# A change to a kernel

A Trainium2 kernel in Tile for eight cores. Each change is traced through the code before it is run; then its result is given, and at the end why.

## The inputs

From the reference program:

~~~python
D_MODEL = 1024
BATCH = 1
SEQ = 256
DEPTH = 1
CHUNK = 64
N_META = 16
EPS = 1e-6
DN_HEADS = 8
DN_HEAD_DIM = 128
DN_QK = DN_HEADS * DN_HEAD_DIM
DN_V = DN_HEADS * DN_HEAD_DIM
CONV_WIDTH = 4
GLA_HEADS = 4
GLA_KEY_DIM = 128
GLA_VAL_DIM = 256
GLA_QK = GLA_HEADS * GLA_KEY_DIM
GLA_V = GLA_HEADS * GLA_VAL_DIM
GLA_RANK = 16
GLA_TAU = 16.0
N_GROUPS = 8
EXPERTS_PER_GROUP = 8
N_EXPERTS = N_GROUPS * EXPERTS_PER_GROUP
TOP_K = 2
D_EXPERT = 512
MOE_BLOCK = 256
IN_SPLITS = (DN_QK, DN_QK, DN_V, DN_V, DN_HEADS, DN_HEADS,
             GLA_QK, GLA_QK, GLA_V, GLA_V, GLA_RANK, D_MODEL, D_MODEL)
D_IN = sum(IN_SPLITS)
kernel_name = 'streaming_hybrid_deltanet_gla_hmoe'
_drawn_inputs = setup_float32
def setup_float32(seed: int = 0) -> dict:
    key = jax.random.key(0)
    ks = jax.random.split(key, 24)
    def nrm(k, shape, scale):
        return jax.random.normal(k, shape, jnp.float32) * scale
    def gain(k, shape):
        return 1.0 + 0.05 * jax.random.normal(k, shape, jnp.float32)
    dt = jnp.exp(jax.random.uniform(ks[5], (DEPTH, DN_HEADS), jnp.float32,
                                    minval=float(np.log(1e-3)), maxval=float(np.log(1e-1))))
    return {
        'x': nrm(ks[0], (BATCH, SEQ, D_MODEL), 1.0),
        'meta_tokens': nrm(ks[1], (N_META, D_MODEL), 1.0),
        'norm_mix': gain(ks[2], (DEPTH, D_MODEL)),
        'w_in': nrm(ks[3], (DEPTH, D_MODEL, D_IN), D_MODEL ** -0.5),
        'conv_dn': nrm(ks[4], (DEPTH, CONV_WIDTH, DN_QK * 2 + DN_V), CONV_WIDTH ** -0.5),
        'a_log': jnp.log(jax.random.uniform(ks[6], (DEPTH, DN_HEADS), jnp.float32, minval=1.0, maxval=16.0)),
        'dt_bias': dt + jnp.log(-jnp.expm1(-dt)),
        'norm_head_dn': gain(ks[7], (DEPTH, DN_HEAD_DIM)),
        'w_proj_dn': nrm(ks[8], (DEPTH, DN_V, D_MODEL), DN_V ** -0.5),
        'w_alpha': nrm(ks[9], (DEPTH, GLA_RANK, GLA_QK), GLA_RANK ** -0.5),
        'b_alpha': nrm(ks[10], (DEPTH, GLA_QK), 0.1),
        'norm_head_gla': gain(ks[11], (DEPTH, GLA_VAL_DIM)),
        'w_proj_gla': nrm(ks[12], (DEPTH, GLA_V, D_MODEL), GLA_V ** -0.5),
        'w_out': nrm(ks[13], (DEPTH, D_MODEL, D_MODEL), D_MODEL ** -0.5),
        'norm_ffn': gain(ks[14], (DEPTH, D_MODEL)),
        'w_group': nrm(ks[15], (DEPTH, D_MODEL, N_GROUPS), D_MODEL ** -0.5),
        'b_group': nrm(ks[16], (DEPTH, N_GROUPS), 0.01),
        'w_router': nrm(ks[17], (DEPTH, D_MODEL, N_EXPERTS), D_MODEL ** -0.5),
        'b_router': nrm(ks[18], (DEPTH, N_EXPERTS), 0.01),
        'w1': nrm(ks[19], (DEPTH, N_EXPERTS, D_MODEL, D_EXPERT), D_MODEL ** -0.5),
        'w3': nrm(ks[20], (DEPTH, N_EXPERTS, D_MODEL, D_EXPERT), D_MODEL ** -0.5),
        'w2': nrm(ks[21], (DEPTH, N_EXPERTS, D_EXPERT, D_MODEL), D_EXPERT ** -0.5),
        'norm_final': gain(ks[22], (D_MODEL,)),
    }
def setup_float32(seed=0):
    import zlib
    import numpy as np
    out = dict(_drawn_inputs(seed))
    spreads = {}
    factors = {'b_group': 5.026, 'b_router': 13.187, 'norm_head_gla': 2.69}
    for name, (base, spread) in spreads.items():
        noise = np.random.default_rng([zlib.crc32(name.encode()), seed]).standard_normal(out[name].shape)
        drawn = base * np.exp(spread * noise) if base else spread * noise
        out[name] = __import__('jax').numpy.asarray(drawn.astype(out[name].dtype))
    for name, factor in factors.items():
        out[name] = (out[name] * factor).astype(out[name].dtype)
    return out
def setup_inputs():
    return {k: jnp.asarray(v).astype(jnp.bfloat16) for k, v in setup_float32(0).items()}
~~~

## The kernel

This version passes the check below. Parts that the changes do not touch are left out, as marked.

~~~python
import numpy as np
from concourse import bass, mybir
F32 = mybir.dt.float32
BF = mybir.dt.bfloat16
HF = mybir.dt.float16
U32 = mybir.dt.uint32
I32 = mybir.dt.int32
AF = mybir.ActivationFunctionType
OP = mybir.AluOpType
AX = mybir.AxisListType
ALLC = ("core_a", "core_b", "hbm")
D = 1024
EPS = 1e-6
CAP = 64
GROUPS = [list(range(8))]
DUMP = None
def input_shard_spec():
    return {
        "a_log": (None, ALLC),
        "dt_bias": (None, ALLC),
        "w_alpha": (None, None, ("core_a", "core_b")),
        "b_alpha": (None, ("core_a", "core_b")),
# ... lines 23 to 32 left out
ARENA_BYTES = 194 * 1024
class Arena:
    def __init__(self, pool, size):
        self.pool, self.holes, self.held = pool, [(0, size)], {}
    def tile(self, shape, dt, name, top=False):
        n = mybir.dt.size(dt)
        for d in shape[1:]:
            n *= d
        n = -(-n // 32) * 32
        holes = list(enumerate(self.holes))
        for i, (o, sz) in holes[::-1] if top else holes:
            if sz >= n:
                if top:
                    self.holes[i:i + 1] = [(o, sz - n)] if sz > n else []
                    o = o + sz - n
                else:
                    self.holes[i:i + 1] = [(o + n, sz - n)] if sz > n else []
                t = self.pool.tile(shape, dt, name=name, offset=o)
                assert name not in self.held, name
                self.held[name] = (o, n)
                return t
        raise ValueError("arena full: %s %d %s" % (name, n, self.holes))
    def free(self, *names):
        for nm in names:
            self.holes.append(self.held.pop(nm))
        self.holes.sort()
        merged = []
        for o, n in self.holes:
            if merged and merged[-1][0] + merged[-1][1] == o:
                merged[-1] = (merged[-1][0], merged[-1][1] + n)
            else:
                merged.append((o, n))
        self.holes = merged
    def room(self, n):
        return any(sz >= n for _, sz in self.holes)
def _consts():
    i = np.arange(128)
    J, I = i[:, None], i[None, :]
    x = J ^ I
    lev = np.where(J < I, np.floor(np.log2(np.maximum(x, 1))), -1)
    return {
        "id": J == I,
        "ui": J <= I,
# ... lines 76 to 80 left out
def kernel(tc, ins, outs):
# ... lines 82 to 84 left out
    V, S, G, T = nc.vector, nc.scalar, nc.gpsimd, nc.tensor
    out = outs[0]
    sq = nc.sync
    L = 272
    OFF = [0, 16, 144]
    NN = [16, 128, 128]
    es = contextlib.ExitStack()
    with es:
        cp = es.enter_context(tc.tile_pool(name="const", bufs=1))
        ps = es.enter_context(tc.tile_pool(name="ps", bufs=7, space=bass.MemoryType.PSUM))
        psy = es.enter_context(tc.tile_pool(name="psy", bufs=1, space=bass.MemoryType.PSUM))
        mp = Arena(es.enter_context(tc.tile_pool(name="arena", bufs=1)), ARENA_BYTES)
        def bank(dt=F32):
            return ps.tile([128, 512 if dt == F32 else 1024], dt, tag="b", name="bk")
        def nosync(inst, *after):
            for a in after:
                tc.add_manual_dep(inst.ins, a.ins.name, mybir.DependencyInfo(mybir.DependencyClass.NoSync, mybir.DependencyReason.DATA), reason="issue order")
            return inst
        x_t = mp.tile([128, 2, D], BF, name="x_t")
        x_m = mp.tile([16, D], BF, name="x_m")
# ... lines 105 to 108 left out
        rwa = cp.tile([20, 128], BF, name="rwa")
        S.dma_start(out=rwa[0:8, :], in_=ins["norm_mix"][0, :].rearrange("(k p) -> k p", p=128))
        cdict = _consts()
        cnames = list(cdict)
        ctab = nc.inline_tensor(np.concatenate([cdict[n].astype(np.float32) for n in cnames], axis=1).astype(ml_dtypes.bfloat16), name="ctab")
        cb = cp.tile([128, len(cnames), 128], BF, name="cb")
# ... lines 115 to 119 left out
        W = {}
        flight = []
        def paced(dma, nq=2, ahead=4):
            end = flight[-1][1] if flight else 0
            done = [d for d, e_ in flight if e_ <= end - ahead]
            if done:
                tc.add_manual_dep(dma.ins, done[-1].ins.name, mybir.DependencyInfo(mybir.DependencyClass.Sync, mybir.DependencyReason.DATA), reason="pacing")
            flight.append((dma, end + nq))
        def late(inst):
            return tc.keep_in_program_order(inst)
        def wload(name, off, n):
            w = mp.tile([128, 8, n], BF, name="w_" + name)
            paced(sq.dma_start(out=w[:], in_=ins["w_in"][0, :, bass.ds(off, n)].rearrange("(k p) c -> p k c", p=128)))
            W[name] = w
# ... lines 134 to 144 left out
        w_pd = mp.tile([128, 8, 128], BF, name="w_pd")
        paced(sq.dma_start(out=w_pd[:], in_=ins["w_proj_dn"][0].rearrange("(k p) c -> p k c", p=128)))
        w_pg = mp.tile([128, 8, 128], BF, name="w_pg")
        paced(sq.dma_start(out=w_pg[:], in_=ins["w_proj_gla"][0].rearrange("(k p) c -> p k c", p=128)))
        w_o = mp.tile([128, 8, 128], BF, name="w_o")
        paced(sq.dma_start(out=w_o[:], in_=ins["w_out"][0].rearrange("(k p) c -> p k c", p=128)))
        x_s = mp.tile([128, 2, 128], BF, name="x_s")
        V.tensor_copy(x_s[:], x_t[:, :, bass.ds(vpid * 128, 128)])
        w_ab = mp.tile([128, 8, 2], BF, name="w_ab")
        w_al = cp.tile([16, 128], BF, name="w_al")
        rwb = cp.tile([12, 128], BF, name="rwb")
        ald = cp.tile([128, 2], BF, name="ald")
        w_r = cp.tile([128, 72], BF, name="w_r")
        b_r = cp.tile([128, 72], BF, name="b_r")
        g_fin = cp.tile([128, 512], BF, name="g_fin")
        pidc = cp.tile([128, 1], F32, name="pidc")
        ranks = nc.inline_tensor(np.arange(8, dtype=np.float32)[:, None], name="ranks")
        w_lr = mp.tile([128, 8, 16], BF, name="w_lr")
        W["lr"] = w_lr
        with nc.allow_non_contiguous_dma(reason="small vectors"):
            for s in range(3):
                G.dma_start(out=rwa[8 + 4 * s:12 + 4 * s, :], in_=ins["conv_dn"][0, :, bass.ds(s * 1024 + gpid * 128, 128)])
# ... lines 167 to 188 left out
        def stream(limit=96, reserve=0, after=None):
            while todo and limit:
                nm, e, q0 = todo[0]
                if (nm, e) not in we:
                    if not mp.room(8192 + reserve):
                        break
                    we[nm, e] = mp.tile([128, 8, 512] if nm != "w2" else [128, 4, D], BF, name="%s_%d" % (nm, e), top=True)
                w = we[nm, e]
                most = {("w2", 7): 1, ("w2", 6): 2}.get((nm, e), 4)
                n = 0
                while n < most and limit and todo and todo[0][:2] == (nm, e):
                    todo.pop(0)
                    n, limit = n + 1, limit - 1
                m = w.shape[1] // 4
                sl_ = slice(q0 * m, (q0 + n) * m)
                dma = sq.dma_start(out=w[:, sl_], in_=ins[nm][0, e].rearrange("(k p) f -> p k f", p=128)[:, sl_])
                if after is not None:
                    tc.add_manual_dep(dma.ins, after.ins.name, mybir.DependencyInfo(mybir.DependencyClass.Sync, mybir.DependencyReason.DATA), reason="behind the exchange")
                    after = None
                nosync(dma, flight[-1][0])
                paced(dma, n)
        stream(40)
        epsc = cp.tile([128, 1], F32, name="epsc")
        V.memset(epsc[:], EPS)
        onesb = cp.tile([128, 128], BF, name="onesb")
        V.memset(onesb[:], 1.0)
        onesf = cp.tile([128, 128], F32, name="onesf")
        V.memset(onesf[:], 1.0)
        idb = Cb["id"]
        idh = cp.tile([128, 128], HF, name="idh")
        V.tensor_copy(idh[:], idb)
        C = {}
        for n in ("id", "ui", "pair"):
            C[n] = cp.tile([128, 128], F32, name="f_" + n)
            V.tensor_copy(C[n][:], Cb[n])
            C[n] = C[n][:]
        lm = cp.tile([128, 7, 128], BF, name="lm")
        usb = cp.tile([128, 128], BF, name="usb")
        V.tensor_scalar(usb[:], Cb["lev"], 0.0, None, OP.is_ge)
        seg = cp.tile([128, L], F32, name="seg")
# ... lines 229 to 231 left out
        qd2 = mp.tile([128, 2, 2, 128], HF, name="qd2")
        V.memset(qd2[:], 0.0)
        iof = cp.tile([128, 64], F32, name="iof")
        G.iota(iof[:], [[1, 64]], base=0, channel_multiplier=0, allow_small_or_imprecise_dtypes=True)
        slot = cp.tile([128, 8], F32, name="slot")
        G.iota(slot[0:64, :], [[CAP, 8]], base=0, channel_multiplier=1, allow_small_or_imprecise_dtypes=True)
        G.iota(slot[64:128, :], [[CAP, 8]], base=0, channel_multiplier=1, allow_small_or_imprecise_dtypes=True)
        S.preload_act_table_set("natural_log_exp_and_others")
        def exp_(o, i, **kw):
            return S.activation(o, i, AF.Exp, **kw)
        def ln1p_(o, i):
            return S.activation(o, i, AF.Ln, bias=1.0)
        def sigmoid_(o, i):
            exp_(o, i, scale=-1.0)
            ln1p_(o, o)
            exp_(o, o, scale=-1.0)
        def rsqrt_(o, i, scale, n=128):
            S.activation(o, i, AF.Ln, scale=scale, bias=epsc[:n, :])
            return exp_(o, o, scale=-0.5)
        XT = [x_m[:, :], x_t[:, 0, :], x_t[:, 1, :]]
        junk = cp.tile([128, D], BF, name="junk")
        hT = mp.tile([128, 8, L], HF, name="hT")
        xn = mp.tile([128, 3, D], HF, name="xn")
        st = mp.tile([128, 3, 2], F32, name="st")
# ... lines 256 to 262 left out
        cola = cp.tile([128, 20], F32, name="cola")
        V.tensor_copy(cola[:], tp[:, 0:20])
        for k in range(8):
# ... lines 266 to 269 left out
            if k % 2:
                V.tensor_scalar(hT[:, k, :], tp[:, 0:L], cola[:, k:k + 1], None, OP.mult)
            else:
                S.activation(hT[:, k, :], tp[:, 0:L], AF.Copy, scale=cola[:, k:k + 1])
        for l in range(7):
            V.tensor_scalar(lm[:, l, :], Cb["levT"], float(l), None, OP.is_equal)
        cwf = cola[:, 8:20].rearrange("p (s j) -> p s j", s=3)
        ENG = mybir.EngineType
        ms = tc.manual_schedule(engines={ENG.PE, ENG.Activation, ENG.DVE, ENG.Pool})
        ms.__enter__()
        def projT(w, m=128, lo=0):
            p = bank()
            for k in range(8):
                T.matmul(p[0:m, 0:L - lo], w[:, k, 0:m], hT[:, k, lo:L], start=(k == 0), stop=(k == 7))
            return p
        def ft(name, n=L, dt=F32):
            return mp.tile([128, n], dt, name=name)
        xc, y, sg, sil, sqq, ri = {}, {}, {}, {}, {}, {}
        for nm in "kqv":
            xc[nm] = ft("xc" + nm, 3 + L)
            V.memset(xc[nm][:, 0:3], 0.0)
            y[nm], sg[nm] = ft("y" + nm), ft("sg" + nm)
            sil[nm] = ft("sil" + nm, L, HF if nm == "v" else F32)
            if nm != "v":
                sqq[nm], ri[nm] = ft("sqq" + nm, L, BF), ft("ri" + nm)
        CS = {"q": 0, "k": 1, "v": 2}
        def evac0(nm, p):
            S.copy(xc[nm][:, 3:], p[:, 0:L])
        def evac1(nm, p):
            S.activation(y[nm][:], p[:, 0:L], AF.Copy, scale=cwf[:, CS[nm], 3:4])
        def conv(nm):
            for j in range(3):
                V.scalar_tensor_tensor(y[nm][:], xc[nm][:, j:j + L], cwf[:, CS[nm], j:j + 1], y[nm][:], OP.mult, OP.add)
        def sig_steps(o, i):
            return [lambda: exp_(o, i, scale=-1.0), lambda: ln1p_(o, o), lambda: exp_(o, o, scale=-1.0)]
        def ssq(nm):
            p = bank()
            T.matmul(p[:, 0:L], onesb[:], sqq[nm][:], start=True, stop=True)
            return p
        ab = mp.tile([128, 3, 2], F32, name="ab")
        V.memset(ab[:], 0.0)
        gcc = mp.tile([128, 3], F32, name="gcc")
        V.memset(gcc[:], 0.0)
        pz, zst = {}, {}
        szr = mp.tile([128, 2, 2, 128], F32, name="szr")
        zr = mp.tile([128, 2, 256], F32, name="zr")
        def zproj(t):
            pz[t] = bank()
            for j, nm in ((0, "z"), (1, "r")):
                for k in range(8):
                    T.matmul(pz[t][:, j * 128:(j + 1) * 128], hT[:, k, OFF[t + 1]:OFF[t + 1] + 128], W[nm][:, k, :], start=(k == 0), stop=(k == 7))
        def zevac(t):
            S.copy(zr[:, t, :], pz[t][:, 0:256])
            th = ft("thz%d" % t, 256)
            zst[t] = sig_steps(th[:], zr[:, t, :]) + [
                lambda: G.tensor_tensor(szr[:, t].rearrange("p a b -> p (a b)"), th[:], zr[:, t, :], OP.mult)]
# ... lines 326 to 349 left out
        aldf = mp.tile([128, 1], F32, name="aldf")
        V.tensor_copy(aldf[:], ald[:, 1:2])
        xa = mp.tile([128, 3], F32, name="xa")
# ... lines 353 to 355 left out
        beta = mp.tile([128, 3], F32, name="beta")
        nea = mp.tile([128, 1], F32, name="nea")
        ax_ = mp.tile([128, 3], F32, name="ax_")
        gg = mp.tile([128, 3], F32, name="gg")
# ... lines 360 to 378 left out
        for t in range(3):
            n = NN[t]
            gb[t] = mp.tile([n, 128], F32, name="gb%d" % t)
# ... lines 382 to 397 left out
        ngc = mp.tile([128, 3], F32, name="ngc")
# ... lines 399 to 403 left out
        for t in (1, 2, 0):
            n = NN[t]
            de = mp.tile([n, n], F32, name="de%d" % t)
# ... lines 407 to 414 left out
        lrT = mp.tile([16, L], HF, name="lrT")
# ... lines 416 to 420 left out
        A = {}
        for t in (1, 2, 0):
            n = NN[t]
            A[t] = mp.tile([n, n], HF, name="A%d" % t)
            V.scalar_tensor_tensor(A[t][0:n, 0:n], pkk[t][0:n, 0:n], beta[0:n, t:t + 1], des[t][0:n, 0:n], OP.mult, OP.mult)
        ams = {}
        def amask(e, t, l0, l1):
            n = NN[t]
            am = mp.tile([n, l1 - l0, n], HF, name="am%d_%d" % (t, l0))
            e.tensor_tensor(am[0:n], A[t][0:n, 0:n].unsqueeze(1).to_broadcast([n, l1 - l0, n]), lm[0:n, l0:l1, 0:n], OP.mult)
            for l in range(l0, l1):
                ams[t, l] = am[0:n, l - l0, :]
# ... lines 433 to 442 left out
        colb = cp.tile([128, 12], F32, name="colb")
        V.tensor_copy(colb[:], tp[:, 0:12])
        DC = {}
        def level_a(lv):
            st_ = {"lv": lv, "ts": [t for t in (1, 2, 0) if 1 << lv < NN[t]], "nd": {}, "p": {}}
            for t in st_["ts"]:
                n = NN[t]
                st_["nd"][t] = mp.tile([n, 2, n], HF, name="D%d_%d" % (t, lv))
                st_["p"][t] = bank(HF if lv == 0 else F32)
                if lv == 0:
                    T.transpose(st_["p"][t][0:n, 0:n], ams[t, 0], idh[0:n, 0:n])
                else:
                    T.matmul(st_["p"][t][0:n, 0:n], ams[t, lv], DC[t][0:n, 0, :], start=True, stop=True)
            return st_
        def level_b(st_):
            lv = st_["lv"]
            st_["Q"] = {}
            for t in st_["ts"]:
                n = NN[t]
                if lv == 0:
                    V.tensor_tensor(st_["nd"][t][0:n, 1, :], idb[0:n, 0:n], ams[t, 0], OP.subtract)
                else:
                    q = mp.tile([n, n], HF, name="Q%d_%d" % (t, lv))
                    S.copy(q[0:n, 0:n], st_["p"][t][0:n, 0:n])
                    st_["Q"][t] = q
        def level_c(st_):
            lv = st_["lv"]
            for t in st_["ts"]:
                n = NN[t]
                nd = st_["nd"][t]
                if lv == 0:
                    V.tensor_tensor(nd[0:n, 0, :], idb[0:n, 0:n], st_["p"][t][0:n, 0:n], OP.subtract)
                else:
                    dc, q = DC[t], st_["Q"][t]
                    p1 = bank()
                    T.matmul(p1[0:n, 0:n], dc[0:n, 1, :], q[0:n, 0:n], start=True, stop=True)
                    if 2 << lv >= n:
                        V.tensor_tensor(nd[0:n, 0, :], dc[0:n, 0, :], p1[0:n, 0:n], OP.subtract)
                    else:
                        T.matmul(p1[0:n, n:2 * n], q[0:n, 0:n], dc[0:n, 1, :], start=True, stop=True)
                        V.tensor_tensor(nd[0:n], dc[0:n], p1[0:n, 0:2 * n].rearrange("p (a b) -> p a b", a=2), OP.subtract)
            DC.update(st_["nd"])
        class Gather:
            def __init__(self, *dst):
                self.dst = dst
                self.es = contextlib.ExitStack()
                self.cc = self.es.enter_context(tc.collective(replica_groups=GROUPS, shared_outs=[d for d in dst if d is not None], sems=len(dst)))
            def send(self, *parts):
                incs = [self.cc.remote_dma_broadcast_einops(self.dst[i], s_, remote_sem=self.cc.sems[i], repeat="R p f -> S p R f") for i, s_ in parts]
                for (i, _), inc in zip(parts, incs):
                    self.cc.wait_inc(self.cc.sems[i], inc, acquire=[self.dst[i]])
# ... lines 494 to 500 left out
        conv("v")
        mp.free(*[a + b for a in ("xc", "y", "sg", "sil", "sqq", "ri", "w_") for b in "kq"], "w_v", "x_t", "x_m", "xn", "gb0", "gb1", "gb2", "de0", "de1", "de2")
        G1 = mp.tile([128, 8, 512], HF, name="G1")
        G2 = mp.tile([128, 8, 256], HF, name="G2")
        G3 = mp.tile([128, 8, 202], F32, name="G3")
        GA = mp.tile([128, 8, 256], HF, name="GA")
        GB = mp.tile([128, 8, 256], HF, name="GB")
        S4 = mp.tile([128, 8, 2], BF, name="S4")
# ... lines 509 to 543 left out
        dm = mp.tile([128, 4, 64], F32, name="dm")
# ... lines 545 to 553 left out
        gvm = mp.tile([16, 256], HF, name="gvm")
        gv = mp.tile([128, 2, 256], HF, name="gv")
# ... lines 556 to 579 left out
        egc = mp.tile([128, 3], F32, name="egc")
        bec = mp.tile([128, 3], F32, name="bec")
        eld = mp.tile([128, 3], F32, name="eld")
# ... lines 583 to 588 left out
        for t in range(3):
            for d, nm in ((kb_tok, "kbt"), (kd_tok, "kdt"), (vb, "vb")):
                d[t] = mp.tile([128, 128], HF, name="%s%d" % (nm, t))
        def dn_ops(t, e):
            n = NN[t]
            if e is S:
                S.activation(kb_tok[t][0:n, :], tpn[t][0:n, 0:128], AF.Copy, scale=bec[0:n, t:t + 1])
                S.activation(kd_tok[t][0:n, :], tpn[t][0:n, 0:128], AF.Copy, scale=eld[0:n, t:t + 1])
                S.activation(vb[t][0:n, :], tpn[t][0:n, 128:256], AF.Copy, scale=beta[0:n, t:t + 1])
            else:
                V.tensor_scalar(kb_tok[t][0:n, :], tpn[t][0:n, 0:128], bec[0:n, t:t + 1], None, OP.mult)
                V.tensor_scalar(kd_tok[t][0:n, :], tpn[t][0:n, 0:128], eld[0:n, t:t + 1], None, OP.mult)
                V.tensor_scalar(vb[t][0:n, :], tpn[t][0:n, 128:256], beta[0:n, t:t + 1], None, OP.mult)
# ... lines 602 to 612 left out
        kd_m = mp.tile([16, 128], HF, name="kd_m")
        V.tensor_copy(kd_m[:], tp[0:16, 0:128])
        kd = mp.tile([128, 2, 128], HF, name="kd")
        V.tensor_copy(kd[:].rearrange("p t c -> p (t c)"), tp[:, 128:384])
        pqk = {}
        QKT = {}
# ... lines 619 to 638 left out
        exp_(ek[:], dmf, scale=-1.0 / 16)
        mp.free("la", "lab", "yv", "sgv", "xcv", "dl", "thz0", "thz1", "zr", "w_gv", "w_gq", "w_gk", "w_z", "w_r", "lrT")
        sb, sf = {}, {}
        for c in range(4):
# ... lines 643 to 689 left out
        def headnorm(nm, p, n, dt_):
            s2 = mp.tile([128, 2], F32, name="s2" + nm)
            S.activation(junk[:, 0:n], p[:, 0:n], AF.Square, accum_out=s2[:, 0:1])
            rsqrt_(s2[:, 1:2], s2[:, 0:1], 1.0 / n)
            return s2
        dn_s = {1: headnorm("d1", po1, 128, None)}
        for c in range(3):
# ... lines 697 to 728 left out
        oT = mp.tile([128, 2, 256], HF, name="oT")
# ... lines 730 to 735 left out
            T.transpose(tpo[:, t * 128:(t + 1) * 128], od[:], idh[:])
        for t in range(2):
            og = ft("og%d" % t, 128, HF)
            V.scalar_tensor_tensor(og[:], pog[t][:, bass.ds(own, 128)], g_s[t][:, 1:2], szr[:, t, 1, :], OP.mult, OP.mult)
            T.transpose(tpg[:, t * 128:(t + 1) * 128], og[:], idh[:])
        S.activation(oT[:, 0, :], tpo[:, 0:256], AF.Copy, scale=colb[:, 8:9])
        o_last = V.tensor_scalar(oT[:, 1, :], tpg[:, 0:256], colb[:, 9:10], None, OP.mult)
        if DUMP:
            DUMP("oT", oT[:])
        sig = {}
        pgt_ = {}
        for nm in ("gd", "gg"):
            pgt_[nm] = projT(W[nm], lo=16)
            sig[nm] = ft("sig" + nm, 256)
        for a_, b_ in zip(sig_steps(sig["gd"][:], pgt_["gd"][:, 0:256]), sig_steps(sig["gg"][:], pgt_["gg"][:, 0:256])):
            a_()
            b_()
        ms.__exit__(None, None, None)
        keep = ("oT", "G1", "G2", "G3", "GA", "GB", "S4", "siggd", "siggg", "w_pd", "w_pg", "w_o", "x_s")
        mp.free(*[n for n in mp.held if n not in keep and n[:3] not in ("w1_", "w2_", "w3_")])
        tp = bank(BF)
        xsT = mp.tile([128, 256], F32, name="xsT")
        for t in range(2):
            T.transpose(tp[:, t * 128:(t + 1) * 128], x_s[:, t, :], idb[:])
        V.tensor_copy(xsT[:], tp[:, 0:256])
        gw = cp.tile([128, 72], F32, name="gw")
        V.tensor_scalar(gw[:], w_r[:], colb[:, 11:12], None, OP.mult)
        def keep_warm(n, gate=None):
            pw_ = bank()
            prev = None
            if gate is not None:
                prev = T.matmul(pw_[:, 0:8], onesb[:], gate, start=True, stop=True)
            for _ in range(n):
                m = T.matmul(pw_[:], onesb[:], lm[:, 0:4, :], start=True, stop=True)
                if prev is not None:
                    nosync(m, prev)
                prev = m
        ag.send((0, oT[:].rearrange("p a b -> p (a b)")))
        stream(7, after=o_last)
        keep_warm(10)
        pd = bank()
        pg = bank()
        for k in range(8):
            T.matmul(pd[:, 0:256], w_pd[:, k, :], G1[:, k, 0:256], start=(k == 0), stop=(k == 7))
        for k in range(8):
            T.matmul(pg[:, 0:256], w_pg[:, k, :], G1[:, k, 256:512], start=(k == 0), stop=(k == 7))
        m1 = mp.tile([128, 256], F32, name="m1")
        V.tensor_tensor(m1[:], pd[:, 0:256], sig["gd"][:], OP.mult)
        m2 = mp.tile([128, 256], F32, name="m2")
        V.tensor_tensor(m2[:], pg[:, 0:256], sig["gg"][:], OP.mult)
        mg = mp.tile([128, 256], HF, name="mg")
        mg_i = V.tensor_tensor(mg[:], m1[:], m2[:], OP.add)
        mp.free("G1", "oT", "siggd", "siggg", "m1", "m2", "w_pd", "w_pg")
        ag.send((1, mg[:]))
        stream(5, after=mg_i)
        pay = mp.tile([128, 202], F32, name="pay")
        payh = pay[:, 0:200].bitcast(HF)
        hsT = mp.tile([128, 256], F32, name="hsT")
        keep_warm(7)
        ms = tc.manual_schedule(engines={ENG.PE, ENG.Activation, ENG.DVE})
        ms.__enter__()
        p = bank()
        for k in range(8):
            T.matmul(p[:, 0:256], w_o[:, k, :], G2[:, k, :], start=(k == 0), stop=(k == 7))
        V.tensor_tensor(hsT[:], p[:, 0:256], xsT[:], OP.add)
        p = bank()
        for t in range(2):
            for k in range(8):
                T.matmul(p[:, t * 128:(t + 1) * 128], G2[:, k, t * 128:(t + 1) * 128], w_o[:, k, :], start=(k == 0), stop=(k == 7))
        prt = bank()
        for t in range(2):
            T.matmul(prt[:, t * 72:(t + 1) * 72], hsT[:, t * 128:(t + 1) * 128], gw[:], start=True, stop=True)
        V.tensor_tensor(payh[:, 0:256], p[:, 0:256], x_s[:].rearrange("p t c -> p (t c)"), OP.add)
        for t in range(2):
            S.activation(junk[:, 0:128], payh[:, t * 128:(t + 1) * 128], AF.Square, accum_out=pay[:, 200 + t:201 + t])
        pay_i = V.tensor_copy(payh[:, 256:400], prt[:, 0:144])
        mp.free("G2", "w_o", "x_s", "hsT", "xsT")
        keep_warm(6)
        ag.send((2, pay[:]))
        gate = [pay_i]
        stream(reserve=24576, after=gate.pop())
        h2 = G3[:, :, 0:128].bitcast(HF).rearrange("p r (t c) -> p r t c", t=2)
        def st2(name, shape=(), dt=F32):
            return mp.tile([128, 2] + list(shape), dt, name=name)
        def per8(a):
            return a.unsqueeze(2).to_broadcast([128, 2, 8])
        def iof8(n=8):
            return iof[:, 0:n].unsqueeze(1).to_broadcast([128, 2, n])
        plg = bank()
        for r in range(8):
            T.matmul(plg[:, 0:144], idh[:], G3[:, r, 128:200].bitcast(HF), start=(r == 0), stop=(r == 7))
        plg3 = plg[:, 0:144].rearrange("p (t c) -> p t c", t=2)
        keep_warm(3)
        ssr, rs = st2("ssr"), st2("rs")
        V.tensor_reduce(ssr[:], G3[:, :, 200:202].rearrange("p r t -> p t r"), AX.X, OP.add)
        rsqrt_(rs[:], ssr[:], 1.0 / D)
        lo = st2("lo", [72])
        mx, mi = st2("mx", [8]), st2("mi", [8], U32)
        gi, oh, nm_, mine, mr = st2("gi"), st2("oh", [8], BF), st2("nm_"), st2("mine"), st2("mr")
        for t in range(2):
            V.scalar_tensor_tensor(lo[:, t, 0:8], plg3[:, t, 0:8], rs[:, t:t + 1], b_r[:, 0:8], OP.mult, OP.add)
        for t in range(2):
            V.max(mx[:, t, :], lo[:, t, 0:8])
        for t in range(2):
            V.max_index(mi[:, t, :], mx[:, t, :], lo[:, t, 0:8])
        V.tensor_copy(gi[:], mi[:, :, 0])
        V.tensor_tensor(oh[:], iof8(), per8(gi[:]), OP.is_equal)
        p = bank()
        T.matmul(p[:, 0:8], usb[:], oh[:, 0, :], start=True, stop=True)
        T.matmul(p[:, 8:16], usb[:], oh[:, 1, :], start=True, stop=False)
        T.matmul(p[:, 8:16], onesb[:], oh[:, 0, :], start=False, stop=True)
        p2 = bank()
        T.matmul(p2[:, 0:8], onesb[:], oh[:, 0, :], start=True, stop=False)
        T.matmul(p2[:, 0:8], onesb[:], oh[:, 1, :], start=False, stop=True)
        V.tensor_scalar(mine[:], gi[:], pidc[:], None, OP.is_equal)
        V.tensor_tensor(mr[:], mine[:], rs[:], OP.mult)
        V.tensor_scalar(nm_[:], mx[:, :, 0], -1.0, None, OP.mult)
        keep_warm(1)
        cu, sl = st2("cu", [8]), st2("sl")
        V.tensor_tensor(cu[:], p[:, 0:16].rearrange("p (t g) -> p t g", t=2), oh[:], OP.mult)
        V.tensor_reduce(sl[:], cu[:], AX.X, OP.add)
        cnt = mp.tile([128, 1], F32, name="cnt")
        cnti = mp.tile([128, 1], I32, name="cnti")
        jk8, gsum, gw_ = mp.tile([128, 8], F32, name="jk8"), st2("gsum"), st2("gw_")
        em, ei = st2("em", [8, 8]), st2("ei", [8])
        mx2, mi2 = st2("mx2", [8]), st2("mi2", [8], U32)
        ti, dv, g12 = st2("ti", [2]), st2("dv"), st2("g12", [2])
        gt, gt2, gth = st2("gt", [8]), st2("gt2", [8]), st2("gth", [8], HF)
        rexp = []
        def gates_0():
            for t in range(2):
                V.scalar_tensor_tensor(lo[:, t, 8:72], plg3[:, t, 8:72], rs[:, t:t + 1], b_r[:, 8:72], OP.mult, OP.add)
        def gates_a():
            V.tensor_tensor(em[:], lo[:, :, 8:72].rearrange("p t (g e) -> p t g e", g=8),
                            oh[:].unsqueeze(3).to_broadcast([128, 2, 8, 8]), OP.mult)
            V.tensor_reduce(ei[:], em[:].rearrange("p t g e -> p t e g"), AX.X, OP.add)
            for t in range(2):
                V.max(mx2[:, t, :], ei[:, t, :])
            V.tensor_tensor(dv[:], mx2[:, :, 1], mx2[:, :, 0], OP.subtract)
            for t in range(2):
                exp_(jk8[:], lo[:, t, 0:8], bias=nm_[:, t:t + 1], accum_out=gsum[:, t:t + 1])
            rexp.append(exp_(dv[:], dv[:]))
        def gates_b():
            for t in range(2):
                V.max_index(mi2[:, t, :], mx2[:, t, :], ei[:, t, :])
            V.tensor_copy(ti[:], mi2[:, :, 0:2])
            V.reciprocal(gw_[:], gsum[:])
            V.tensor_scalar(g12[:, :, 0], dv[:], 1.0, None, OP.add)
            V.reciprocal(g12[:, :, 0], g12[:, :, 0])
            V.tensor_tensor(g12[:, :, 0], g12[:, :, 0], gw_[:], OP.mult)
            V.tensor_tensor(g12[:, :, 1], g12[:, :, 0], dv[:], OP.mult)
            V.tensor_tensor(gt[:], iof8(), per8(ti[:, :, 0]), OP.is_equal)
            V.tensor_tensor(gt2[:], iof8(), per8(ti[:, :, 1]), OP.is_equal)
            V.tensor_tensor(gt[:], gt[:], per8(g12[:, :, 0]), OP.mult)
            V.tensor_tensor(gt2[:], gt2[:], per8(g12[:, :, 1]), OP.mult)
            V.tensor_tensor(gth[:], gt[:], gt2[:], OP.add)
            V.tensor_reduce(cnt[:], p2[:, 0:8], AX.X, OP.max)
            V.tensor_copy(cnti[:], cnt[:])
        ob = mp.tile([128, 2, D], BF, name="ob")
        RES = 9216
        def moe(b):
            before = set(mp.held)
            X = "_b%d" % b
            def mt(shape, dt, name):
                return mp.tile(shape, dt, name=name + X)
            if b:
                sb_ = mt([128, 2], F32, "slb")
                V.tensor_scalar(sb_[:], sl[:], -float(b * CAP), None, OP.add)
            else:
                sb_ = sl
            selr = mt([128, 2, CAP], HF, "selr")
            sel = mt([128, 2, CAP], BF, "sel")
            for t in range(2):
                V.tensor_scalar(selr[:, t, :], iof[:], sb_[:, t:t + 1], mr[:, t:t + 1], OP.is_equal, OP.mult)
            xg = mt([128, 8, CAP], HF, "xg")
            px = {}
            for h in range(2):
                px[h] = bank()
                for k in range(4):
                    for t in range(2):
                        T.matmul(px[h][:, k * CAP:(k + 1) * CAP], h2[:, h * 4 + k, t, :], selr[:, t, :], start=(t == 0), stop=(t == 1))
            if b == 0:
                keep_warm(2)
                gates_0()
            V.tensor_tensor(xg[:, 0:4, :], px[0][:, 0:256].rearrange("p (k s) -> p k s", k=4),
                            colb[:, 0:4].unsqueeze(2).to_broadcast([128, 4, CAP]), OP.mult)
            for k in range(4, 8):
                S.activation(xg[:, k, :], px[1][:, (k - 4) * CAP:(k - 3) * CAP], AF.Copy, scale=colb[:, k:k + 1])
            if b == 0:
                gates_a()
                gates_b()
            for t in range(2):
                G.tensor_scalar(sel[:, t, :], iof[:], sb_[:, t:t + 1], mine[:, t:t + 1], OP.is_equal, OP.mult)
            Y = psy.tile([128, 512], F32, tag="Y", name="Y")
            if b == 0:
                stream(reserve=RES, after=gate.pop() if gate else None)
            v1 = mt([128, 2], F32, "v1")
            v2 = mt([128, 2], F32, "v2")
            pos = mt([128, 2], F32, "pos")
            posb = mt([128, 2, 128], HF, "posb")
            pT = mt([128, 256], F32, "pT")
            us = mt([128, 8, 256], BF, "us")
            gsl = mt([64, 8], F32, "gsl")
            late(S.preload_act_table_set("silu_and_others"))
            ph, hid, hT_ = {}, {}, {}
            def load(e):
                if b == 0:
                    return
                for nm in ("w1", "w3", "w2"):
                    w = mp.tile([128, 8, 512] if nm != "w2" else [128, 4, D], BF, name="%s_%d%s" % (nm, e, X), top=True)
                    sq.dma_start(out=w[:], in_=ins[nm][0, e].rearrange("(k p) f -> p k f", p=128))
                    we[nm, e] = w
            def up(e, ks, lo_=0, hi=512):
                for k in ks:
                    for a, nm in ((0, "w1"), (1, "w3")):
                        T.matmul(ph[e][a * 64:(a + 1) * 64, lo_:hi], xg[:, k, :], we[nm, e][:, k, lo_:hi], start=(k == 0), stop=(k == 7))
            def act(e, lo_=0, hi=512):
                n = hi - lo_
                si = mt([64, n], F32, "si%d_%d" % (e, lo_))
                S.activation(si[:], ph[e][0:64, lo_:hi], AF.Silu)
                hid[e, lo_] = mt([64, n], BF, "hid%d_%d" % (e, lo_))
                V.scalar_tensor_tensor(hid[e, lo_][:], si[:], gsl[:, e:e + 1], ph[e][64:128, lo_:hi], OP.mult, OP.mult)
            def turn(e, lo_=0, hi=512):
                n = (hi - lo_) // 128
                pt = bank(BF)
                for f in range(n):
                    T.transpose(pt[:, f * 64:(f + 1) * 64], hid[e, lo_][:, f * 128:(f + 1) * 128], idb[0:64, 0:64])
                h_ = mt([128, n, CAP], BF, "hidT%d_%d" % (e, lo_))
                V.tensor_copy(h_[:].rearrange("p f s -> p (f s)"), pt[:, 0:n * 64])
                for f in range(n):
                    hT_[e, lo_ // 128 + f] = h_[:, f, :]
                mp.free("si%d_%d%s" % (e, lo_, X), "hid%d_%d%s" % (e, lo_, X))
            def down(e):
                for f in range(4):
                    for h in range(2):
                        T.matmul(Y[h * 64:(h + 1) * 64, :], hT_[e, f], we["w2", e][:, f, h * 512:(h + 1) * 512],
                                 start=False, stop=(e == 7 and f == 3))
                sfx = "" if b == 0 else X
                mp.free("w1_%d%s" % (e, sfx), "w3_%d%s" % (e, sfx), "w2_%d%s" % (e, sfx))
                mp.free(*[n for n in mp.held if n.startswith("hidT%d_" % e)])
                if b == 0:
                    stream(reserve=RES, after=gate.pop() if gate else None)
            load(0)
            for e in range(8):
                if e < 7:
                    load(e + 1)
                ph[e] = bank()
                up(e, range(0, 6))
                if e:
                    turn(e - 1)
                up(e, range(6, 8))
                if e == 0:
                    pg_ = bank()
                    for t in range(2):
                        T.matmul(pg_[0:64, 0:8], sel[:, t, :], gth[:, t, :], start=(t == 0), stop=(t == 1))
                    V.tensor_copy(gsl[:], pg_[0:64, 0:8])
                act(e)
                if e == 7:
                    keep_warm(4)
                    turn(7)
                if e:
                    down(e - 1)
                else:
                    for t in range(2):
                        for h in range(2):
                            T.matmul(Y[h * 64:(h + 1) * 64, :], sel[:, t, :], h2[:, h * 4:(h + 1) * 4, t, :], start=(t == 0), stop=False)
                    V.tensor_scalar(v1[:], sb_[:], 0.0, None, OP.is_ge)
                    V.tensor_scalar(v2[:], sb_[:], float(CAP), None, OP.is_lt)
                    V.tensor_tensor(v1[:], v1[:], v2[:], OP.mult)
                    V.scalar_tensor_tensor(pos[:], gi[:], float(CAP), sb_[:], OP.mult, OP.add)
                    V.scalar_tensor_tensor(pos[:], pos[:], 1.0, v1[:], OP.add, OP.mult)
                    V.tensor_scalar(pos[:], pos[:], -1.0, None, OP.add)
                    for t in range(2):
                        V.tensor_scalar(posb[:, t, :], onesf[:], pos[:, t:t + 1], None, OP.mult)
                if e == 1:
                    pp = bank()
                    for t in range(2):
                        T.matmul(pp[:, t * 128:(t + 1) * 128], posb[:, t, :], idh[:], start=True, stop=True)
                    V.tensor_copy(pT[:], pp[:, 0:256])
                if 2 <= e <= 5:
                    for r in (2 * e - 4, 2 * e - 3):
                        V.tensor_scalar(us[:, r, :], pT[:], slot[:, r:r + 1], None, OP.is_equal)
            keep_warm(3)
            down(7)
            fo = mt([128, 2, 256], HF, "fo")
            sy = mt([128, 1], F32, "sy")
            syh = mt([128, 2], BF, "syh")
            if b:
                GA_, GB_, S4_ = mt([128, 8, 256], HF, "GA"), mt([128, 8, 256], HF, "GB"), mt([128, 8, 2], BF, "S4")
                ag4 = Gather(None, None, None, GA_[:], GB_[:], S4_[:])
            else:
                GA_, GB_, S4_, ag4 = GA, GB, S4, ag
            for c in range(2):
                V.tensor_tensor(fo[:, c, :], Y[:, c * 256:(c + 1) * 256], g_fin[:, c * 256:(c + 1) * 256], OP.mult)
            S.activation(junk[:, 0:512], Y[:], AF.Square, accum_out=sy[:])
            late(S.preload_act_table_set("natural_log_exp_and_others"))
            V.tensor_copy(syh[:, 0:1], sy[:])
            V.tensor_tensor(syh[:, 1:2], sy[:], syh[:, 0:1], OP.subtract)
            ag4.send((3, fo[:, 0, :]), (4, fo[:, 1, :]), (5, syh[:]))
            ag4.es.close()
            keep_warm(10)
            po = {}
            for t in range(2):
                for h in range(2):
                    po[t, h] = bank()
            sst = mt([128, 2], F32, "sst")
            rst = mt([128, 2], F32, "rst")
            for c, GC in ((0, GA_), (1, GB_)):
                for t in range(2):
                    for r in range(8):
                        for h in range(2):
                            T.matmul(po[t, h][:, c * 256:(c + 1) * 256], us[h * 64:(h + 1) * 64, r, t * 128:(t + 1) * 128], GC[h * 64:(h + 1) * 64, r, :],
                                     start=(r == 0), stop=(r == 7))
                if c == 0:
                    pr = bank()
                    for t in range(2):
                        for r in range(8):
                            T.matmul(pr[:, 2 * t:2 * t + 2], us[:, r, t * 128:(t + 1) * 128], S4_[:, r, :], start=(r == 0), stop=(r == 7))
                    V.tensor_reduce(sst[:], pr[:, 0:4].rearrange("p (t c) -> p t c", t=2), AX.X, OP.add)
                    rsqrt_(rst[:], sst[:], 1.0 / D)
                for t in range(2):
                    o4 = ob[:, t, :].rearrange("p (h n) -> p h n", h=2)[:, :, c * 256:(c + 1) * 256]
                    for h in range(2):
                        o, p_ = o4[:, h, :], po[t, h][:, c * 256:(c + 1) * 256]
                        if b:
                            V.scalar_tensor_tensor(o, p_, rst[:, t:t + 1], o, OP.mult, OP.add)
                        elif h:
                            S.activation(o, p_, AF.Copy, scale=rst[:, t:t + 1])
                        else:
                            V.tensor_scalar(o, p_, rst[:, t:t + 1], None, OP.mult)
                    sq.dma_start(out=out[0, t * 128:(t + 1) * 128, :].rearrange("p (h n) -> p h n", h=2)[:, :, c * 256:(c + 1) * 256], in_=o4)
            mp.free(*[n for n in mp.held if n not in before and n[:3] not in ("w1_", "w2_", "w3_")])
        moe(0)
        ms.__exit__(None, None, None)
        nblk = nc.values_load(cnti[0:1, 0:1], min_val=0, max_val=256)
        with tc.If(nblk > CAP):
            with tc.manual_schedule(engines={ENG.PE, ENG.Activation, ENG.DVE}):
                moe(1)
            with tc.If(nblk > 2 * CAP):
                with tc.manual_schedule(engines={ENG.PE, ENG.Activation, ENG.DVE}):
                    moe(2)
                with tc.If(nblk > 3 * CAP):
                    with tc.manual_schedule(engines={ENG.PE, ENG.Activation, ENG.DVE}):
                        moe(3)
~~~

## The check

Each version is built for the chip and then run in the instruction-level simulator with its race detector on. The run must end, and the outputs must be finite and agree with the reference within bounds. A version can fail by a data race, a semaphore race, a deadlock, NaN or inf, wrong values, a read of memory that it has not written, or a refusal by the build. The simulator fills memory that was never written with NaN and refuses most reads of bytes that still belong to an earlier tile. Tile gives a tile its slot at its first write; tiles of one tag take their slots in the order in which the code first writes them, while other ready work may be reordered; a deadlock over slots is found when the kernel is built. The race detector takes semaphore waits and drains, with what follows from them, as order. Queue order serves between TensorE's matmuls and transposes, except in the row-tile case below; on another engine it does not order a compute instruction's write after an earlier compute instruction's read, whatever the distance. It also counts as data races, when nothing orders them, two engines on one PSUM bank and 32-partition quadrant, reads included; two matmuls from different row tiles of one tiling mode into one bank and quadrant; and two Pool instructions in which different Q7 cores both read or both write the same 16 partitions, the cores being counted from each operand's start partition. A wait on an engine's compute instruction covers its earlier compute instructions. Most reads of SBUF or PSUM bytes last written under another tensor's name are refused, padding included.

## Change 1, to the kernel above

~~~diff
--- before.py
+++ after.py
@@ -890,9 +890,11 @@
             V.tensor_tensor(gt2[:], gt2[:], per8(g12[:, :, 1]), OP.mult)
             V.tensor_tensor(gth[:], gt[:], gt2[:], OP.add)
             V.tensor_reduce(cnt[:], p2[:, 0:8], AX.X, OP.max)
-            V.tensor_copy(cnti[:], cnt[:])
+            V.tensor_scalar(cnti[:], cnt[:], CAP + 0.5, None, OP.is_gt)
         ob = mp.tile([128, 2, D], BF, name="ob")
         RES = 9216
+        flag = []
+        ALL5 = (ENG.PE, ENG.Activation, ENG.DVE, ENG.Pool, ENG.SP)
         def moe(b):
             before = set(mp.held)
             X = "_b%d" % b
@@ -977,6 +979,10 @@
                     stream(reserve=RES, after=gate.pop() if gate else None)
             load(0)
             for e in range(8):
+                if b == 0 and e == 3:
+                    flag.append(nc.values_load(cnti[0:1, 0:1], min_val=0, max_val=1))
+                if b == 0 and e == 6:
+                    tc.switch_hint(dict.fromkeys(ALL5, flag[0]), 2, label="more")
                 if e < 7:
                     load(e + 1)
                 ph[e] = bank()
@@ -1033,18 +1039,20 @@
             V.tensor_tensor(syh[:, 1:2], sy[:], syh[:, 0:1], OP.subtract)
             ag4.send((3, fo[:, 0, :]), (4, fo[:, 1, :]), (5, syh[:]))
             ag4.es.close()
-            keep_warm(10)
+            return us, GA_, GB_, S4_
+        def finish(b, us, GA_, GB_, S4_, X):
+            def mt(shape, dt, name):
+                return mp.tile(shape, dt, name=name + X)
             po = {}
-            for t in range(2):
-                for h in range(2):
-                    po[t, h] = bank()
             sst = mt([128, 2], F32, "sst")
             rst = mt([128, 2], F32, "rst")
             for c, GC in ((0, GA_), (1, GB_)):
                 for t in range(2):
+                    for h in range(2):
+                        po[t, h] = bank()
                     for r in range(8):
                         for h in range(2):
-                            T.matmul(po[t, h][:, c * 256:(c + 1) * 256], us[h * 64:(h + 1) * 64, r, t * 128:(t + 1) * 128], GC[h * 64:(h + 1) * 64, r, :],
+                            T.matmul(po[t, h][:, 0:256], us[h * 64:(h + 1) * 64, r, t * 128:(t + 1) * 128], GC[h * 64:(h + 1) * 64, r, :],
                                      start=(r == 0), stop=(r == 7))
                 if c == 0:
                     pr = bank()
@@ -1056,7 +1064,7 @@
                 for t in range(2):
                     o4 = ob[:, t, :].rearrange("p (h n) -> p h n", h=2)[:, :, c * 256:(c + 1) * 256]
                     for h in range(2):
-                        o, p_ = o4[:, h, :], po[t, h][:, c * 256:(c + 1) * 256]
+                        o, p_ = o4[:, h, :], po[t, h][:, 0:256]
                         if b:
                             V.scalar_tensor_tensor(o, p_, rst[:, t:t + 1], o, OP.mult, OP.add)
                         elif h:
@@ -1064,16 +1072,20 @@
                         else:
                             V.tensor_scalar(o, p_, rst[:, t:t + 1], None, OP.mult)
                     sq.dma_start(out=out[0, t * 128:(t + 1) * 128, :].rearrange("p (h n) -> p h n", h=2)[:, :, c * 256:(c + 1) * 256], in_=o4)
-            mp.free(*[n for n in mp.held if n not in before and n[:3] not in ("w1_", "w2_", "w3_")])
-        moe(0)
+        def mark():
+            return list(mp.holes), dict(mp.held)
+        def reset(m):
+            mp.holes, mp.held = list(m[0]), dict(m[1])
+        got = moe(0)
+        keep_warm(10)
         ms.__exit__(None, None, None)
-        nblk = nc.values_load(cnti[0:1, 0:1], min_val=0, max_val=256)
-        with tc.If(nblk > CAP):
+        m1 = mark()
+        for arm in tc.Switch(dict.fromkeys(ALL5, flag[0]), 2, hint="more"):
+            reset(m1)
             with tc.manual_schedule(engines={ENG.PE, ENG.Activation, ENG.DVE}):
-                moe(1)
-            with tc.If(nblk > 2 * CAP):
-                with tc.manual_schedule(engines={ENG.PE, ENG.Activation, ENG.DVE}):
-                    moe(2)
-                with tc.If(nblk > 3 * CAP):
-                    with tc.manual_schedule(engines={ENG.PE, ENG.Activation, ENG.DVE}):
-                        moe(3)
+                finish(0, *got, "_f%d" % arm)
+                m2 = mark()
+                for b in range(1, 4) if arm else ():
+                    reset(m2)
+                    got_b = moe(b)
+                    finish(b, *got_b, "_g%d" % b)
~~~

### Trace

1. The hunks in order.
 - `gates_b`: `cnti` (I32 [128,1]) takes a compare result instead of a copy of `cnt`.
 - New names `flag` and `ALL5`.
 - In `moe`, for `b == 0`: a `values_load` of `cnti` at e = 3 and a `switch_hint` at e = 6.
 - `moe` returns `us, GA_, GB_, S4_`; `finish` takes over the tail. Its `po` tiles (tag "b", 7 banks) are now made per column half, in columns 0:256.
 - The evacuation line reads `[:, 0:256]`.
 - The free at the end of `moe` goes; `mark` and `reset` save and restore the arena lists.
 - The nested `If`s become a two-armed `Switch`; arm 1 runs blocks 1 to 3 without further tests.

2. The flag. `V.tensor_scalar(cnti[:], cnt[:], CAP + 0.5, None, OP.is_gt)` reads F32 `cnt` in SBUF and gives 0 or 1 into I32. `cnt` is a maximum of integer counts held in F32, so 64 gives 0 and 65 gives 1, the same boundary as `nblk > CAP`. `min_val=0, max_val=1` covers both results. One SBUF input and an immediate are legal on VectorE. Any other reader of `cnti` expecting a count? The only other use was the removed `values_load`.

3. Does every core take the same arm? `p2` is `onesb` times `oh` over both token tiles, so every partition holds the group totals for all 256 tokens. `oh` comes from `G3`, which gathers the parts of all eight cores. The sends inside arm 1 are therefore entered by all cores or none.

4. The load at e = 3. `cnti` is written in `gates_b()`, called for b = 0 before the expert loop, so DVE issues the write long before. Could PE, ACT or DVE block there for ever? Each waits on that DVE write, which depends on `p2`, `lo` and `exp_` results issued before `load(0)`; PE's part precedes as well. On SP the load may sit between weight DMAs, but its wait is for the same DVE write, which needs none of the weights streamed after it. No cycle is found. The bytes of `cnti` stay held: nothing in the moe loop frees that name, and both marks contain it.

5. The hint at e = 6 names the register loaded at e = 3, so `flag[0]` exists: e = 3 runs before e = 6 and only for b = 0. The label "more" matches the one given to `Switch`. How the builder lowers the hint inside a manual schedule is not in the printed lines, and the Trainium skill does not say; nothing in the arguments is inconsistent.

6. Names. `finish` uses `ob`, `out`, `bank`, `rsqrt_`, `sq` from the kernel scope and its own `mt` with suffix `X`. `got = moe(0)` supplies four tiles. `m1 = mark()` rebinds a Python name whose tile was consumed earlier by `mg`. Suffixes `_f0`, `_f1`, `_g1` to `_g3` differ, and `reset` restores `held`, so `assert name not in self.held` is not met.

7. PSUM in `finish`. For c = 0: `po[0,0]`, `po[0,1]`, `po[1,0]`, `po[1,1]`, then `pr`, five tiles. For c = 1: `po[0,0]` and `po[0,1]` make seven; `po[1,0]` is the eighth and needs a slot back. Does its release depend on something issued later? The c = 0 evacuations come in code before any c = 1 matmul; they need `rst`, which needs `pr`, whose matmuls precede c = 1 on PE. The slots come back, and the ninth tile follows the same way. The dict overwrites `po[t, h]` only after the c = 0 evacuation lines were traced. Earlier holders (`ph`, `pt`, `pp`, `pw_`) have their last accesses in `moe` or `keep_warm`. No slot deadlock.

8. Row tiles. K = 64 operands at `h*64` give row tiles 0 and 64. Within a half, h = 0 writes `po[t,0]` and h = 1 writes `po[t,1]`, in separate live tiles and so separate banks, as the Trainium skill's PSUM page asks for different row tiles. Can a c = 1 tile of h = 0 land in a bank last written by h = 1? Yes, but only after the evacuation of the old tile, which waited for its matmuls; that chain is a semaphore order. Each `po` opens with `start=(r == 0)` at columns 0:256 and no second group shares its bank, so the PSUM page's clearing of a whole zero region cuts off nothing. `p_` reads the same 0:256. The output slice `c * 256:(c + 1) * 256` of `o4` is unchanged, so values land where they did.

9. `GA_`, `GB_`, `S4_` for block 0. `ag4.send` with `acquire=[self.dst[i]]` and the close both precede the `Switch`; the matmuls in the arms read after that. `keep_warm(10)` now sits between them and writes only its own bank, from `onesb` and `lm`. `us` is complete after e = 5.

10. `ob`. Is it read before it is written? Every (t, h, c) piece is written by `finish(0)` in each arm: V for h = 0, S for h = 1. For b > 0 the `scalar_tensor_tensor` adds onto that. Arm 1 starts with `finish(0, *got, "_f%d" % arm)`, so it does not rely on arm 0. The write of `finish(1)` follows the first output DMA's read of the same piece, and the second DMA follows that write, so the two DRAM writes of one region are chained too.

11. Empty blocks in arm 1. If the largest count is, say, 100, block 2 has `sl - 128` negative everywhere and `selr`, `sel` are zeros. `xg` is zero, silu(0) is 0, `Y` is written as zeros by the `start` matmuls, and `fo` and `sy` are zero. `pos` becomes -1, `us` zeros, `sst` 0, and `rst` is exp(-0.5·ln(1e-6)) = 1000, finite. The sum adds 0 times 1000. No NaN and no change of value.

12. Arena. With the final free gone, block 0's tiles stay: `us` 4096 bytes, `xg` 1024, `pT` 1024, `fo` 1024, `posb` 512 and smaller ones. Held beside them are `G3` 6464, `GA` and `GB` 4096 each, and `ob` 4096. Block b needs two experts of weights, 6 × 8192 = 49152, plus its own set and 8 KiB of gather tiles. This is near 100 KiB of 194, far from the limit. Every streamed weight of block 0 was freed by `down`. `reset(m2)` puts block 2 over block 1's offsets, and `reset(m1)` puts `sst_f1` over `sst_f0`. Is an old tile accessed after the new one's first write? Block 1's last accesses are in `finish(1)`, traced before `moe(2)`; arm 0's tiles are not named in arm 1. That overlay is of the kind `free` already produced, since `free` never speaks to the pool.

13. Activation tables. `finish` uses Ln and Exp; the preload of `natural_log_exp_and_others` ends `moe`, on every path into `finish`. The ScalarE page says a missing function gives wrong smooth values, but also that the compiler's pass puts a load before an activation needing one; the set already agrees here.

14. Weighing. Banks, values and lifetimes all close. The riskiest new access is the c = 1 `po` tile taking a bank from c = 0; it is closed by the evacuation lines standing before the next pass of `for c, GC in`. What remains is how the builder treats the load and hint in the manual schedule and a first write of `ob` inside an arm; no printed line turns either into a fault. The forecast is that the version passes.

Verdict before the run: it passes the check (chance of passing: 76 in 100).

### Result

The version passed the check.

## Why change 1 passed

A near version deadlocked:

~~~text
concourse.bass_interp.DeadlockException: Deadlock detected!
Tile pT_b1_1944 (needed by I-2042, InstTensorCopy from kernel.py::1020) is waiting for a slot of tag 'offset=9248 bytes=1024 bufs=1 align_bytes=32' of pool 'arena' (bufs=1); live tiles on the bytes of that tag's free slots: us_b0_1264.
Tile w2_4_b1_2091 (needed by I-2092, InstDMACopy from kernel.py::948) is waiting for a slot of tag 'offset=149504 bytes=8192 bufs=1 align_bytes=32' of pool 'arena' (bufs=1); all of that tag's slots are held by w2_1_b1_1958.
[cut]
~~~

From that version to this one:

~~~diff
--- before.py
+++ after.py
@@ -1077,5 +1077,4 @@
         def reset(m):
             mp.holes, mp.held = list(m[0]), dict(m[1])
-        m0 = mark()
         got = moe(0)
         keep_warm(10)
@@ -1086,7 +1085,7 @@
             with tc.manual_schedule(engines={ENG.PE, ENG.Activation, ENG.DVE}):
                 finish(0, *got, "_f%d" % arm)
+                m2 = mark()
                 for b in range(1, 4) if arm else ():
-                    reset(m0)
-                    mp.free(*[n for n in mp.held if n[:3] in ("w1_", "w2_", "w3_")])
+                    reset(m2)
                     got_b = moe(b)
                     finish(b, *got_b, "_g%d" % b)
~~~

The easiest place to break is the arena state from which arm 1 lays out block 1. `us_b0` is allocated by `moe(0)`, before the `Switch`, but is read by `finish(0, *got, ...)` inside the arms. The near version did `reset(m0)`, a mark taken before `moe(0)`, so the arena counted block 0's bytes as free. Its message says so: `pT_b1_1944` waits for 1024 bytes at offset 9248, and the live tile there is `us_b0_1264`. `finish(0)` stands earlier in that same arm, so tracing the reads earlier did not free the slot. Likely rule: Tile does not release, inside an arm, a tile made before the `Switch` and read in its arms. The message shows the live tile; it does not state this rule. The `w2_4_b1_2091` line is likely a consequence: block 1 stopped, so `w2_1_b1_1958` was never released.

Here `m2 = mark()` follows `finish(0, ...)`, and the free at the end of `moe` is gone, so `held` contains `us_b0`, `GA`, `GB` and `S4`. `reset(m2)` gives block 1 other bytes. Blocks 2 and 3 overlay tiles made in the same arm, which built. Which arm ran is not shown.

On a chip. No chip run of this version is shown, and a pass in the simulator leaves that open.

The trace in hindsight. The forecast was right. Step 12 decided it by noting that block 0's tiles stay held, but it closed the overlay on trace order: "Block 1's last accesses are in `finish(1)`, traced before `moe(2)`". The near version also traced `finish(0)` before `moe(1)` and deadlocked; what likely matters is that block 1's tiles are made inside the arm. Step 12 is also false in "Block b needs two experts of weights, 6 × 8192 = 49152": `load(e + 1)` precedes `down(e - 1)`, so three are held, 9 × 8192 = 73728 bytes, and the total is nearer 115 than "near 100 KiB", still below 194. Step 14 names the `po` banks, not the arena, as riskiest. Step 5 rested on unseen hint lowering; the pass settles that it builds.

To carry over. When a kernel's tail moves into switch arms and arena offsets are rewound there, check that the rewind point still holds every tile made before the switch and read inside it; earlier reads in the same arm did not free such a tile here.
